# A change to a kernel

A Trainium2 kernel in raw Bass. Each change is traced through the code before it is run; then its result is given, and at the end why.

## The inputs

From the reference program:

~~~python
D_MODEL = 1024
BATCH = 1
SEQ = 512
DEPTH = 1
D_MIX = D_MODEL
D_REC = D_MIX // 2
D_ATT = D_MIX - D_REC
N_LRU_BLOCKS = 8
LRU_BLOCK = D_REC // N_LRU_BLOCKS
LRU_C = 8.0
CONV_WIDTH = 4
HEAD_DIM = 64
N_HEADS = D_ATT // HEAD_DIM
DILATED_PATTERNS = ((128, 1), (512, 4), (2048, 16))
ROPE_THETA = 10000.0
NORM_EPS = 1e-6
NEG_INF = -1e30
D_IN_PROJ = 2 * D_REC + 4 * D_ATT
SPLIT_IDX = (D_REC, 2 * D_REC, 2 * D_REC + D_ATT, 2 * D_REC + 2 * D_ATT, 2 * D_REC + 3 * D_ATT)
GRID_W = 64
CTX_LEN = 256
N_BRANCH = 3
BRANCH_WIDTH = D_MODEL // 2
POOL_WINDOWS = (2, 4, 8, 16)
POOL_GROUPS = len(POOL_WINDOWS)
POOL_GROUP_DIM = BRANCH_WIDTH // POOL_GROUPS
DIFF_HEAD_DIM = 64
DIFF_HEADS = BRANCH_WIDTH // (2 * DIFF_HEAD_DIM)
DIFF_V_DIM = 2 * DIFF_HEAD_DIM
DIFF_QK_WIDTH = DIFF_HEADS * 2 * DIFF_HEAD_DIM
DIFF_V_WIDTH = DIFF_HEADS * DIFF_V_DIM
ROPE_AXIS_FREQS = DIFF_HEAD_DIM // 4
Q_BLOCK = 128
RWKV_HEAD = 64
RWKV_HEADS = BRANCH_WIDTH // RWKV_HEAD
DECAY_LORA = 64
def setup_inputs(seed=0):
    out = dict(first_inputs(seed))
    for name, value in second_inputs(seed + 1).items():
        if name != "x":
            out[name + "_2"] = value
    return out
def setup_inputs(seed=0):
    import zlib
    import numpy as np
    out = dict(_drawn_inputs(seed))
    spreads = {}
    factors = {'conv_b': 3.531,
     'b_rg_a': 8.0,
     'b_rg_x': 8.0,
     'norm1_g_2': 4.24,
     'norm2_g_2': 3.234,
     'pool_scale_2': 3.405,
     'q_norm_g_2': 8.0,
     'k_norm_g_2': 8.0,
     'lambda_qk_2': 4.548,
     'subln_g_2': 27.596,
     'decay_w2_2': 6.55,
     'aaa_a0_2': 2.711,
     'aaa_a2_2': 3.628,
     'k_k_2': 22.417,
     'k_a_2': 3.399,
     'gn_w_2': 43.028,
     'gn_b_2': 64.0}
    for name, (base, spread) in spreads.items():
        noise = np.random.default_rng([zlib.crc32(name.encode()), seed]).standard_normal(out[name].shape)
        drawn = base * np.exp(spread * noise) if base else spread * noise
        out[name] = jnp.asarray(drawn.astype(out[name].dtype))
    for name, factor in factors.items():
        out[name] = (out[name] * factor).astype(out[name].dtype)
    return out
~~~

## The kernel

This version passes the check below. Parts that the changes do not touch are left out, as marked.

~~~python
import math
from contextlib import ExitStack
import numpy as np
import concourse.bass as bass
from concourse import mybir
F = mybir.dt.float32
I32 = mybir.dt.int32
U32 = mybir.dt.uint32
ALU = mybir.AluOpType
ACT = mybir.ActivationFunctionType
AX = mybir.AxisListType.X
D = 1024
S = 512
# ... lines 14 to 21 left out
NCOL = 53100
# ... lines 23 to 72 left out
    def wait_ge(self, *tokens):
        for sem, value in tokens:
            if value > self.seen.get(id(sem), 0):
                self.seen[id(sem)] = value
                self.e.wait_ge(sem, value)
# ... lines 78 to 184 left out
class Arena:
    def __init__(self, tile, n, top=0):
        self.t, self.n, self.top = tile, n, top
    def get(self, w, dt=None, **dims):
        a = self.t[:, self.top:self.top + w]
        self.top += w
        assert self.top <= self.n, (self.top, self.n)
        if dt is not None:
            a = a.bitcast(dt)
        if dims:
            names = " ".join(dims)
            a = a.rearrange(f"p ({names}) -> p {names}", **dims)
        return a
# ... lines 198 to 212 left out
class Stream:
    def __init__(self, bufs, counts, order):
        self.bufs, self.counts = bufs, counts
        self.slot = {c: n % len(bufs) for n, c in enumerate(order)}
        self.before = {c: order[n - len(bufs)] for n, c in enumerate(order) if n >= len(bufs)}
    def buf(self, c):
        return self.bufs[self.slot[c]]
    def count(self, c):
        return self.counts[self.slot[c]]
    def landed(self, c):
        return self.count(c)["w", c]
MAIN_CHUNKS = [0, 1, 2, 3, 6, 7, 8, 9, 10, 11, 4, 5, *range(14, 24), 12, 13, 24, 25, *range(26, 34), *range(40, 45)]
# ... lines 225 to 235 left out
def build(nc, T_):
# ... lines 237 to 253 left out
    with ctx:
        A_ = ctx.enter_context(nc.sbuf_tensor("arena", [128, NCOL], F))
        PSUM = ctx.enter_context(nc.psum_tensor("psum", [128, 8, 512], F))
        def sem(n):
            return ctx.enter_context(nc.semaphore(n))
        T, V, A, G, Y = Line(sem("s_pe"), False), Line(sem("s_dve"), True), Line(sem("s_act"), True), \
# ... lines 260 to 268 left out
        d_g1, d_n1, d_n3, d_tb, d_xd, d_br, d_rw, d_gn, d_i0, d_y0 = [
            dma(n) for n in ("g1", "n1", "n3", "tb", "xd", "br", "rw", "gn", "i0", "y0")]
        d_xb, d_re0, d_re1, d_rt, d_fd, d_sc, d_ix, d_rc = [
            dma(n) for n in ("xb", "re0", "re1", "rt", "fd", "sc", "ix", "rc")]
        d_xg, d_yo = [dma("xg0"), dma("xg1")], [dma("yo0"), dma("yo1")]
        d_xgo, d_yoo = [dma("xgo0"), dma("xgo1")], [dma("yoo0"), dma("yoo1")]
        d_sp, d_kr, d_gw = [dma(f"sp{i}") for i in range(3)], [dma("kr0"), dma("kr1")], [dma(f"gw{i}") for i in range(3)]
        d_b4 = [dma("b40"), dma("b41")]
        d_gs, d_gl = dma("gs"), [dma(f"gl{i}") for i in range(8)]
        d_y12, d_out = [dma(f"y12_{i}") for i in range(4)], dma("out")
        ar = Arena(A_, NCOL)
        wbufs = [ar.get(4096) for _ in range(3)]
        W = Stream(wbufs, [dma(f"w{i}") for i in range(3)], MAIN_CHUNKS)
        cst, par, eps = ar.get(NCONST), ar.get(NPARAM), ar.get(4)
        cs, lamc, iov, iovn = ar.get(256, k=8, v=32), ar.get(1), ar.get(16, I32), ar.get(1, I32)
        C = {n: cst[:, a:b] for n, (a, b) in CONSTS.items()}
        P = {n: par[:, a:b] for n, (a, b) in COLS.items()}
        ident, ones = C["ident"], C["ones"]
        mark0 = ar.top
        X, HT = ar.get(4096, t=4, d=1024), ar.get(4096, k=8, s=512)
        base = ar.top
        r0 = ar.get(4096)
        sg = r0[:, 0:24]
        bias = ar.get(512)
        mrow = [ar.get(512) for _ in range(3)]
        small1, sq1 = ar.get(64), ar.get(1024)
        mods = small1[:, 40:56]
        ht1 = [r0[:, 1024 * i:1024 * (i + 1)] for i in range(4)]
        XA, XC = ar.get(2064, m=4, s=516), ar.get(2048, m=4, s=512)
        dead = Arena(A_, 0, ar.top)
        GA, QT, KT = [ar.get(2048, m=4, s=512) for _ in range(3)]
        VN, GB = [ar.get(2048, t=4, s=512) for _ in range(2)]
        tm = [ar.get(512) for _ in range(6)]
        LNC = ar.get(LNC_N)
        COS, SIN = ar.get(512), ar.get(512)
        dead.n = ar.top
        lws, nbb, st1, nst = ar.get(32), ar.get(512), ar.get(64), ar.get(64)
        posb, ang, rk, ru = tm[0].bitcast(I32), tm[1], tm[2], tm[3]
        lw = [lws[:, 4 * i:4 * i + 4] for i in range(8)]
        wbd = r0[:, 0:1024]
        sl = [r0[:, 512 * i:512 * (i + 1)] for i in range(8)]
        Sb, Pb, PTb, YB = sl[0:2], [sl[2], sl[3], tm[3]], sl[4:6], sl[6:8]
        YBT = XA.rearrange("p m s -> p (m s)")[:, 0:2048].rearrange("p (m s) -> p m s", m=4)
        G1, np_, gsc, shc, n1, gs1, sh1, sq2 = [dead.get(1024) for _ in range(8)]
        msb, ht2 = [dead.get(1024) for _ in range(2)], [dead.get(1024) for _ in range(2)]
        CX = dead.get(2048, t=2, d=1024)
        HCT = r0[:, 0:2048].rearrange("p (k s) -> p k s", k=8)
        ar.top = base + 2048
        small = ar.get(64)
        mark2 = ar.top
        TB = ar.get(NROPE)
        RP = {n: TB[:, a:b] for n, (a, b) in ROPES.items()}
        PW, lqb, SUB = ar.get(512, g=4, d=128), ar.get(256), ar.get(512)
        mark3 = ar.top
        PP = ar.get(4 * 528, m=4, s=528)
        pt = [ar.get(528) for _ in range(2)]
        B0 = ar.get(2048, m=4, s=512)
        QD, KD, VD = ar.get(2048, m=4, s=512), ar.get(3072, m=4, s=768), ar.get(3072, t=6, s=512)
        tmd = [ar.get(512) for _ in range(4)]
        B1, st2 = ar.get(2048, m=4, s=512), ar.get(64)
        Pm2 = [ar.get(768) for _ in range(2)]
        over = Arena(A_, mark3 + 4 * 528 + 2 * 528 + 2048, mark3)
        Pm = [[over.get(768) for _ in range(2)] for _ in range(2)] + [Pm2]
        AT = [over.get(768) for _ in range(2)]
        ATN = [tmd[0], tmd[1]]
        ar.top = mark2
        R, K, VR = ar.get(2048, m=4, s=512), ar.get(3072, m=4, s=768), ar.get(3072, t=6, s=512)
        WL, AL, SG, KK = ar.get(768), ar.get(768), ar.get(512), ar.get(3072, m=4, s=768)
        YS = ar.get(2048, t=4, s=512)
        W2, A2, G2 = ar.get(512), ar.get(512), ar.get(512)
        mk_top = ar.top
        MK = ar.get(NMASK)
        IRK, COEF, STG, ka1 = ar.get(32, m=4, h=8), ar.get(32, t=4, h=8), ar.get(64), ar.get(4)
        MM = {n: MK[:, a:b] for n, (a, b) in MASKS.items()}
        mark4 = ar.top
        PR, vt, kt = [ar.get(772) for _ in range(2)], [ar.get(768) for _ in range(2)], [ar.get(768) for _ in range(2)]
        m01 = ar.get(16)
        ar.top = mark4
        GW, GBi, B2 = W2.rearrange("p (m s) -> p m s", m=4), A2.rearrange("p (m s) -> p m s", m=4), R
        def place(first, w, **dims):
            for r in (*first, ar):
# ... lines 350 to 369 stand in the diff
                parts = [rflat[:, 1536:2048], g_(512), g_(512)] if d == 0 else [rflat[:, 512 * i:512 * i + 512] for i in range(3)]
                self.own = [a.rearrange("p (m s) -> p m s", m=4) for a in parts]
                self.DD = [ar.get(8, m=4, c=2) for _ in range(3)]
                self.stg = STG[:, 32 * d:32 * d + 32]
                self.order = ([0, 1, 2, 3, 4, 5], [1, 0, 5, 4, 3, 2])[d]
                self.halves = ((0, 1), (1, 0))[d]
                self.bank, self.ybank, self.ring = (4 * d,), (1,), (4 * d + 2, 4 * d + 3)
                self.q = [self.ex.rearrange("p m s -> p (m s)"), (WL, AL)[d][:, 0:512]]
            def part(self, t, n, c):
                return (R[:, :, 128 * (c - 2):128 * (c - 1)], K[:, :, c4(c)], KK[:, :, c4(c)])[t] if n == 0 else self.own[t]
        c4 = lambda n: slice(128 * n, 128 * n + 128)
        recs = [Rec(d) for d in range(2)]
        GO, GP3 = ar.get(512), [ar.get(512, k=4, n=128) for _ in range(3)]
        b01_top = mark2 + 10240 + SMALL + 8192
        assert b01_top >= mark4
# ... lines 385 to 391 stand in the diff
        GI, TIx = [ar.get(32, U32, t=4, e=8) for _ in range(2)]
        TV = ar.get(32, t=4, e=8)
        RT = ar.get(4 * 36, t=4, e=36)
        EQ, LE, E1, E2, IN, RK, Q_, QP, DM = [ar.get(128, t=4, e=32) for _ in range(9)]
        EF, DF, Gg = [ar.get(8, t=4, e=2) for _ in range(3)]
        grp, sm_, pg, dif, exd, g1_, g2_ = [ar.get(4) for _ in range(7)]
        gex = ar.get(16, t=4, e=4)
        OVi, OVx, cnt, ov, o1, onesr = [ar.get(32) for _ in range(6)]
        EID, EB = ar.get(16), ar.get(32)
        SUM = ar.get(160, t=5, e=32)
        DI, TOK, IDX = ar.get(8, I32, t=4, e=2), ar.get(4, I32), ar.get(NB, I32)
        keep = ar.top
        assert keep == mark2 + 10240 + SMALL, keep - mark2 - 10240
        rowA, gs2, sh2, n2 = [ar.get(1024) for _ in range(4)]
        sq3 = n2
        WRT = ar.get(288, k=8, e=36)
        assert ar.top <= mk_top
        ar.top = mark2 + 2048
        ht3 = [ar.get(1024) for _ in range(4)]
        tt_ = [ar.get(512) for _ in range(2)]
        ar.top = mark2 + 8192
        YO = [ar.get(1024) for _ in range(2)]
        ar.top = keep
        rest = [ar.get(4096) for _ in range(2)]
        assert ar.top == b01_top
        ar.top += 4096
        rest += [ar.get(4096), HT.rearrange("p k s -> p (k s)")]
        ar.top = mark2
        XG = [ar.get(1024) for _ in range(2)]
        XT = [ar.get(1024, k=8, s=128) for _ in range(2)]
        SGm, AC = [ar.get(512) for _ in range(2)], [ar.get(512) for _ in range(2)]
        ACT_T = [ar.get(512, k=4, s=128) for _ in range(2)]
        rowC = ar.get(1024)
        assert ar.top <= mark2 + 8192
        j0 = len(MAIN_CHUNKS) % 3
        ebufs = [wbufs[j0], B01.rearrange("p b m s -> p (b m s)"), wbufs[(j0 + 1) % 3], wbufs[(j0 + 2) % 3], *rest]
        def used(n):
            return [c for p in range(n + 1) for c in [(p, q) for q in range(4 if p < n else 0)] + [(p - 1, q) for q in (4, 5) if p]]
        WE = Stream(ebufs, [dma(f"we{i}") for i in range(8)], used(NP))
        WO = Stream(ebufs[0:6], [dma(f"wo{i}") for i in range(6)], used(NO))
        y12 = [[ebufs[i // 2][:, 1024 * (2 * (i % 2) + j):1024 * (2 * (i % 2) + j + 1)] for j in range(2)] for i in range(4)]
        hl = lambda k: HT[:, k, :]
        hc = lambda k: HCT[:, k, :]
        wk = lambda c: W.buf(c).rearrange("p (k n) -> p k n", k=8)
        wq = lambda c: W.buf(c).rearrange("p (k n) -> p k n", k=4)
        q4 = lambda b: b.rearrange("p (q s) -> p q s", q=4)
        def load(c):
            if c in W.before:
                Y.wait_ge(T["w", W.before[c]])
            Y.dma(W.buf(c), T_["w"][c], W.count(c).up("w", c))
        def modulation_quarters(b, w, half_):
            for t in range(4):
                k = 4 * half_ + t
                T.mm(b[32 * t:32 * t + 32, :], cs[:, k, :], w[:, k, :], half_ == 0, half_ == 1)
        def modulation_row(j):
            T.wait_ge(V["cs"], W.landed(j), *ps.take(ALL8, "mr", j))
            for half_ in range(2):
                modulation_quarters(ps["mr", j], wk(j), half_)
            T.then_inc("w", j)
        def modulation_columns(j):
            T.wait_ge(A["mr", j], d_cst["cst"], *ps.take(ALL8, "mc", j))
            row, b = mrow[j % 3], ps["mc", j]
            for m in range(4):
                T.mm(b[:, m:m + 1], row[:, m * 128:(m + 1) * 128], C["pick"][:, 0:1], True, True)
            T.then_inc("mc", j)
        def turn8(name, n, h, ring):
            for half in range(2):
                T.wait_ge(*ps.take(ring, name, n, half))
                b = ps[name, n, half]
                for q in range(4):
                    T.tr(b[:, c4(q)], h[:, c4(4 * half + q)], ident)
                T.then_inc(name, n, half)
        def turn8_act(name, n, dst, i):
            A.wait_ge(T[name, n, 0])
            A.act(dst[:, 0:4, c4(i)], q4(ps[name, n, 0]), ACT.Copy).then_inc(name, n, 0)
            ps.free(A.last(), name, n, 0)
        def turn8_dve(name, n, dst, i):
            V.wait_ge(T[name, n, 1])
            V.cp(dst[:, 4:8, c4(i)], q4(ps[name, n, 1])).then_inc(name, n, 1)
            ps.free(V.last(), name, n, 1)
        def pre_sync():
            Y.dma(par, T_["params"], d_par.up("par"))
            Y.dma(cst, T_["consts"], d_cst.up("cst"))
            Y.dma(bias[0:18, :], T_["bias"], d_bias.up("bias"))
            load(0)
            load(1)
            Y.dma(X, x_in, d_x.up("x"))
# ... lines 479 to 554 left out
        def proj1_tensor():
# ... lines 556 to 561 left out
            for c, m in PROJ1:
                T.wait_ge(W.landed(c), *ps.take(ALL8, "p1", c, m))
# ... lines 564 to 574 left out
        def proj1_scalar():
# ... lines 576 to 578 left out
            for c, m in PROJ1:
# ... lines 580 to 591 left out
                else:
                    A.act(GB[:, m, :], b, ACT.Sigmoid).then_inc("gb", m)
        def proj1_vector():
# ... lines 595 to 624 left out
            for c, m in PROJ1:
# ... lines 626 to 629 left out
                if c in (7, 11):
                    g = (GA if c == 7 else GB)[:, m, :]
                    V.wait_ge(A["ga" if c == 7 else "gb", m])
# ... lines 633 to 639 left out
        def ada_tensor(j, q, ring):
            c, M = ada_chunk(j), ada_m(j)
            if q < 2:
                if q == 0:
                    T.wait_ge(W.landed(c), *ps.take(ring, "ada", j))
# ... lines 645 to 817 left out
        def att_vector():
# ... lines 819 to 823 left out
            for x in range(len(IT1) + 3):
# ... lines 825 to 835 left out
                if 0 <= x - 3 < len(IT1) and IT1[x - 3][1] == 7:
# ... lines 837 to 845 left out
                    V.wait_ge(A["gb", i])
                    V.tt(y, y, GB[:, i, :], ALU.mult).then_inc("yg", i)
# ... lines 848 to 853 left out
        def out1_sync():
# ... lines 855 to 857 left out
            Y.wait_ge(T["pv1", 31], V["yb", 3], A["yr", 3], *mods_stored(15))
            Y.dma(CX, ctx_in, d_n1.up("cx"))
            Y.dma(shc, row(1, 0), d_n1.up("shc"))
            Y.dma(gsc, row(1, 1), d_n1.up("gsc"))
            Y.dma(n1, T_["norm1_g_2"].partition_broadcast(128), d_n1.up("n1"))
            Y.dma(sh1, row(0, 0), d_n3.up("sh1"))
            Y.dma(gs1, row(0, 1), d_n3.up("gs1"))
# ... lines 865 to 872 left out
        def out1_tensor():
            T.wait_ge(V["yan"])
            for i in range(4):
                for hf in range(2):
                    T.wait_ge(W.landed(12 + hf), V["ybt", i], *ps.take(ALL8, "mix", i, hf))
# ... lines 878 to 971 left out
        def proj2_tensor():
# ... lines 973 to 987 left out
            for n, m in TILES2:
                c = CHUNK2[n]
                T.wait_ge(W.landed(c), *ps.take(ALL8, "p2", n, m))
# ... lines 991 to 1198 left out
        def gate_load(i):
            n, m, h_ = i // 16, i // 2 % 8, i % 2
            if i > 2:
                Y.wait_ge(T["gw", i - 3])
            src = T_["w"][34 + 2 * n + m // 4, :, 1024 * (m % 4) + 512 * h_:1024 * (m % 4) + 512 * h_ + 512]
            Y.dma(GP3[i % 3].rearrange("p k n -> p (k n)"), src, d_gw[i % 3].up(i))
        def proj3_sync():
            for c in (30, 31, 32, 33):
                load(c)
            Y.wait_ge(*end3())
# ... lines 1209 to 1214 left out
        def proj3_tensor():
# ... lines 1216 to 1230 left out
            for c, m, fi in TILES3:
                T.wait_ge(W.landed(c))
# ... lines 1233 to 1342 left out
        def rec_order():
            def slot(n):
# ... lines 1345 to 1358 left out
            for d in range(2):
                row = [("p1", 0, 0), ("p2", 0, 0), ("p3", 0, 0)]
                for n in range(7):
                    row += slot(n)
# ... lines 1363 to 1398 left out
        def rec_sync():
            Y.dma(idxd.rearrange("(r b) o -> r (b o)", b=NB), T_["zeros_i"], d_i0.up("i0"))
            Y.dma(ydv[:, NP:NB, :], T_["zeros"].unsqueeze(1).broadcast_to([128, NO, D]), d_y0.up("y0"))
            for j in range(24):
# ... lines 1403 to 1405 left out
                Y.wait_ge(A["gt", *GJ[j]])
                Y.dma(gd[j], GO, d_gs.up("gs", j))
# ... lines 1408 to 1461 left out
        def rec_tensor(step, d, n, h_, fin):
            B, c = recs[d], recs[d].order[n]
            GB, GK, AR, KNB, TT, ring = B.GB[n % 2], B.GK[n % 2], B.AR[n % 2], B.KNB[n % 2], B.TT[n % 2], B.ring
# ... lines 1465 to 1494 left out
            elif step == "ti":
                T.wait_ge(V["tt0", d, n], *ps.take(ring, "ti", d, n))
                for h in range(8):
                    for p in range(2):
                        T.mm(h8(ps["ti", d, n])[rows(p), h, :], TT[rows(p), h, :], MM["id64"][rows(p), :], True, True)
                T.then_inc("ti", d, n)
            elif step[0] == "x":
                lv = int(step[1])
                T.wait_ge(A["ti", d, n] if lv == 1 else V["tu", d, n, lv - 1], *ps.take(ring, "lx", d, n, lv))
                for h in range(8):
                    for p in range(2):
                        T.mm(h8(ps["lx", d, n, lv])[rows(p), h, :], GB[rows(p), h, 0:64], B.TI[rows(p), h, :], True, True)
                T.then_inc("lx", d, n, lv)
            elif step[0] == "u":
                lv = int(step[1])
                T.wait_ge(V["xb", d, n, lv], *ps.take(ring, "lu", d, n, lv))
                b = h8(ps["lu", d, n, lv])
                for h in range(8):
                    hh = slice(h, h + 1)
                    for p in range(2):
                        T.mm(b[rows(p), h, 32:64], B.XB[rows(p), h, :], half(TT[rows(p), hh, :], lv)[:, 0, :, 1 - d, :], True, True)
                    if lv < 5:
                        for p in range(2):
                            T.mm(b[rows(p), h, 0:32], TT[rows(p), h, :], half(B.XB[rows(p), hh, :], lv)[:, 0, :, d, :], True, True)
                T.then_inc("lu", d, n, lv)
            elif step == "a":
# ... lines 1521 to 1523 left out
                for m in range(4):
                    for q in range(2):
                        h = 2 * m + q
                        T.mm(b[rows(p ^ q), 64 * m:64 * m + 64], GK[rows(p), h, 0:64], VR[rows(p), c, h * 64:(h + 1) * 64],
# ... lines 1528 to 1535 left out
            elif step == "s":
                p = B.halves[h_]
                T.wait_ge(A["x0", d, n, h_], V["tu", d, n, 5])
                b = ps["x0", d, n, h_]
                for m in range(4):
                    for q in range(2):
                        h = 2 * m + q
                        T.mm(b[rows(p ^ q), 64 * m:64 * m + 64], TT[rows(p), h, :], B.X0[rows(p), h * 64:h * 64 + 64], True, True)
# ... lines 1544 to 1554 left out
            elif step == "y":
                if lat(d, n):
                    T.wait_ge(*ps.take(B.ybank, "y", d, n))
                    b, kept = ps["y", d, n], [B.MP[(2 * n + B.halves[p]) % 4] for p in range(2)]
                    for m in range(4):
# ... lines 1560 to 1562 left out
                        for q in range(2):
                            h, hs = 2 * m + q, slice(128 * m + 64 * q, 128 * m + 64 * q + 64)
                            for p in range(2):
                                T.mm(b[rows(p), hs], GK[rows(p), h, 64:128], VR[rows(p), c, hs], False, False)
                            for p in range(2):
                                T.mm(b[rows(p), hs], GB[rows(p), h, 64:128], B.SA[rows(p), hs], False, False)
# ... lines 1569 to 1580 left out
            else:
                T.mark("rend", d)
        def rec_scalar(step, d, n, h_, fin):
            B, c = recs[d], recs[d].order[n]
            if step == "p1":
                for k, (dst, b0) in enumerate(((B.sig, "w0"), (B.ag, "a0"))):
# ... lines 1587 to 1595 left out
            elif step == "p2":
                A.wait_ge(V["ls", d, n])
                for m in range(4):
                    A.act(B.e2[:, m, :], B.ag[:, m, :], ACT.Identity, scale=P["k_a"][:, m:m + 1], bias=ka1[:, m:m + 1])
# ... lines 1600 to 1604 left out
                L8, own_ = B.L.rearrange("p m (c t) -> p (m c) t", c=2), B.Lr[:, :, 1 - d:65 - d]
                A.act(own_, L8, ACT.Exp, scale=-KAPPA)
                A.act(B.ex, B.L, ACT.Exp, scale=KAPPA)
# ... lines 1608 to 1618 left out
            elif step == "ti":
# ... lines 1620 to 1622 left out
                A.act(B.TI, h8(ps["ti", d, n]), ACT.Copy).then_inc("ti", d, n)
# ... lines 1624 to 1646 left out
            elif step == "end":
                A.mark("rend", d)
        def rec_gpsimd():
            G.wait_ge(*end4())
            for d in range(2):
                for b in (*recs[d].GB, *recs[d].GK):
# ... lines 1653 to 1658 left out
            for n in range(1, 6):
                for d in range(2):
# ... lines 1661 to 1663 left out
                    for t in range(3):
                        if t or lat(d, n):
                            src, o = kd[t].rearrange("p (m s) -> p m s", m=4), 128 * c - (256 if t == 0 else 0)
                            G.dma(recs[d].own[t], src[:, :, o:o + 128], d_kr[d].up("kr", n, t))
# ... lines 1668 to 1670 left out
            for d in range(2):
                G.mark("rend", d)
        def rec_vector(step, d, n, h_, fin):
            B, c = recs[d], recs[d].order[n]
            GB, GK, AR, TT = B.GB[n % 2], B.GK[n % 2], B.AR[n % 2], B.TT[n % 2]
            lm = lambda dd, lv: bm(MM["lm%d" % dd][:, 64 * lv:64 * lv + 64], 8)
            flat = lambda a: a.rearrange("p m s -> p (m s)")
            if step == "p2":
                L, sig, back = flat(B.L), flat(B.sig), slice(None, None, (1, -1)[d])
# ... lines 1680 to 1682 left out
                V.scan(L[:, back], MM["rs%d" % d][:, back], sig[:, back]).then_inc("ls", d, n)
# ... lines 1684 to 1686 left out
                V.stt(B.ag, B.ag, -1.0, B.part(2, n, c), ALU.mult, ALU.mult)
                V.tt(B.e2, B.e2, B.part(1, n, c), ALU.mult)
            elif step == "p3":
# ... lines 1690 to 1694 left out
                V.tt(B.KB[:, 1], B.ag, B.ex, ALU.mult).then_inc("kb1", d, n)
                ar_ = lambda j: AR[:, :, j, :].rearrange("p m (c t) -> p m c t", c=2)
                lr = lambda o: B.Lr[:, :, o:o + 64].rearrange("p (m c) t -> p m c t", c=2)
                of = lambda a: a.rearrange("p m (c t) -> p m c t", c=2)
                if n == 1:
                    V.wait_ge(*spilled(), *first_read())
                V.tt(ar_(0), of(B.part(2, n, c)), lr(d), ALU.mult)
                if lat(d, n):
                    V.tt(ar_(1), of(B.part(0, n, c)), lr(1 - d), ALU.mult)
                V.then_inc("ar", d, n)
                V.tt(B.KB[:, 0], B.e2, B.ex, ALU.mult).then_inc("kb0", d, n)
                if lat(d, n):
                    V.tt(B.e2, B.e2, B.part(0, n, c), ALU.mult)
                V.mark("e2", d, n)
            elif step in ("g1", "g2"):
                nm, dst = (("b", GB), ("k", GK))[step == "g2"]
                w = wide3(d, n)
                if n > 1:
                    V.wait_ge(T["done", d, n - 2])
                for q in range(2):
                    V.wait_ge(T["g", d, n, nm, q])
                    V.pred(dst[:, q:8:2, 0:w], bm(MM["si%d" % d].bitcast(U32)[:, 0:w], 4), m4(ps["g", d, n, nm, q])[:, :, 0:w])
                    ps.free(V.last(), "g", d, n, nm, q)
                V.then_inc("g", d, n, nm)
                if step == "g1":
                    V.tt(TT, GB[:, :, 0:64], lm(1 - d, 0), ALU.mult)
                    V.tt(TT, TT, bm(MM["id64"], 8), ALU.add).then_inc("tt0", d, n)
                elif lat(d, n):
                    V.wait_ge(T["co", d, n])
                    if second(n):
                        V.tt(COEF[:, c - 2, :], COEF[:, c - 2, :], ps["co", d, n][:, 0:8], ALU.add)
                    else:
                        V.cp(COEF[:, c - 2, :], ps["co", d, n][:, 0:8])
                    ps.free(V.last(), "co", d, n)
            elif step[0] == "x":
                lv = int(step[1])
                V.wait_ge(T["lx", d, n, lv])
                if lv > 1 or n:
                    V.wait_ge(T["lu", d, n, lv - 1] if lv > 1 else T["lu", d, n - 1, 5])
                V.tt(B.XB, h8(ps["lx", d, n, lv]), lm(d, lv), ALU.mult).then_inc("xb", d, n, lv)
                ps.free(V.last(), "lx", d, n, lv)
            elif step[0] == "u":
                lv = int(step[1])
                b = h8(ps["lu", d, n, lv])
                V.wait_ge(T["lu", d, n, lv])
                if lv < 5:
                    o = half(B.TI, lv)[:, :, :, d, :]
                    V.tt(o, o, b[:, :, 0:32].rearrange("p h (b m) -> p h b m", m=1 << lv), ALU.add)
                o = half(TT, lv)[:, :, :, 1 - d, :]
                V.tt(o, o, b[:, :, 32:64].rearrange("p h (b m) -> p h b m", m=1 << lv), ALU.add).then_inc("tu", d, n, lv)
                ps.free(V.last(), "lu", d, n, lv)
            elif step == "a":
                if (n, h_) == (0, 0):
                    V.wait_ge(G["z", d])
                    V.zero(B.MP[0]).then_inc("mp", d, 0)
            elif step == "m":
                i = 2 * n + h_ + 1
                V.wait_ge(T["ms", d, n, h_])
                if i > 3:
                    V.wait_ge(T["done", d, i // 2 - 2])
                if i < 12:
                    V.tt(B.MP[i % 4], m4(ps["x0", d, n, h_][:, 256:512]), B.MP[(i - 1) % 4], ALU.add)
                    ps.free(V.last(), "x0", d, n, h_)
                    V.tt(B.MP[i % 4], B.MP[i % 4], bc(B.DD[n % 3][:, :, B.halves[h_]], 64), ALU.mult).then_inc("mp", d, i)
                else:
                    ps.free(T["ms", d, n, h_], "x0", d, n, h_)
            elif step == "y":
                if second(n):
                    V.wait_ge(T["y", d, n], A["y", c])
                    V.tt(YS[:, c - 2, :], YS[:, c - 2, :], ps["y", d, n], ALU.add)
                    ps.free(V.last(), "y", d, n)
                    fin[d, n] = finish_vector(d, n, c, B.q[n == 5], B.stg, T["y", d, n])
            elif step == "f":
                next(fin[d, n], None)
            elif step == "end":
                V.mark("rend", d)
        rend = lambda d: (T["rend", d], V["rend", d], A["rend", d], G["rend", d])
        def merge_sync():
            def gate(j):
                Y.dma(gt[j % 8], gd[j], d_gl[j % 8].up(j))
            Y.wait_ge(*rend(0), d_gs["gs", 23])
            for j in range(8):
# ... lines 1777 to 1782 stand in the diff
                gate(j)
                if j == 12:
                    load(43)
# ... lines 1786 to 1797 stand in the diff
            G.dma(gs2, mods2[0, 4096:5120].partition_broadcast(128), d_rt.up("gs"))
            G.dma(sh2, mods2[0, 3072:4096].partition_broadcast(128), d_rt.up("sh"))
            G.dma(n2, T_["norm2_g_2"].partition_broadcast(128), d_rt.up("n2"))
            G.dma(WRT, T_["w_router"].rearrange("(k p) e -> p k e", p=128), d_rt.up("wr"))
            G.dma(TOK, T_["tok"], d_rt.up("tok"))
        def merge_tensor(last):
            for n, m in GJ:
                cb = 40 + n
                T.wait_ge(d_b4[n]["w"] if n < 2 else W.landed(cb), *ps.take(BRBANK, "br", n, m))
                if m == 0:
                    T.wait_ge(*([d_re0["b0"], d_re1["b1"]] if n < 2 else [A["b2", c] for c in (2, 3, 4, 5)]))
                for k in range(4):
                    T.mm(ps["br", n, m], wq(cb)[:, k, c4(m)], br[n][:, k, :], k == 0, k == 3)
                T.then_inc("br", n, m)
                for g in last:
                    next(g, None)
                if m == 7:
                    T.mark("w", cb)
                if (n, m) == (1, 7):
                    T.mark("br0")
        def merge_scalar(last):
            A.wait_ge(*rend(0), *rend(1))
            for j, (n, m) in enumerate(GJ):
                A.wait_ge(d_gl[j % 8][j])
                A.act(gt[j % 8], gt[j % 8], ACT.Sigmoid).then_inc("sgt", n, m)
                for g in last:
                    next(g, None)
                if (n, m) == (1, 7):
                    A.mark("br0")
        def merge_vector(last):
            V.wait_ge(*rend(0), *rend(1))
            for j, (n, m) in enumerate(GJ):
                if (n, m) == (2, 0):
                    V.mark("br0")
                    V.wait_ge(T["br0"], A["br0"])
                    V.zero(onesr, value=1.0)
                    V.zero(GP, value=-3.0e38)
                    V.zero(SUM[:, 0, :])
                    V.zero(LE, value=-3.0e38)
                    V.wait_ge(d_rt["tok"])
                    V.stt(gs2, gs2, 1.0, n2, ALU.add, ALU.mult)
                gg = gt[j % 8]
                V.wait_ge(A["sgt", n, m], T["br", n, m])
                if n == 0:
                    V.tt(MG[:, m, :], gg, ps["br", n, m], ALU.mult)
                    ps.free(V.last(), "br", n, m)
                else:
                    V.tt(gg, gg, ps["br", n, m], ALU.mult)
                    ps.free(V.last(), "br", n, m)
                    V.tt(MG[:, m, :], MG[:, m, :], gg, ALU.add)
                V.then_inc("mg", n, m)
                for g in last:
                    next(g, None)
        def route_gpsimd():
            G.wait_ge(V["di"], d_i0["i0"], d_rt["tok"])
            for i in range(4):
                for j in range(2):
                    G.scatter(idxd, DI[:, i, j:j + 1], TOK[:, i:i + 1], d_sc.up(i, j))
            G.wait_ge(d_sc[3, 1])
            G.dma(IDX, idxd.rearrange("(r b) o -> r (b o)", b=NB), d_ix.up("ix"))
        def route_tensor():
            T.wait_ge(V["mg", 2, 7])
            for i in range(5):
                if i < 4:
                    for hf in range(2):
                        T.wait_ge(W.landed(43 + hf), *ps.take(ALL8, "ow", i, hf))
                        for k in range(8):
                            T.mm(ps["ow", i, hf], MG[:, k, c4(i)], wk(43 + hf)[:, k, :], k == 0, k == 7)
                        T.then_inc("ow", i, hf)
                        if i == 3:
                            T.mark("w", 43 + hf)
                if i:
                    T.wait_ge(V["h3", i - 1])
                    turn8("f4", i - 1, ht3[i - 1], ALL8)
                    T.wait_ge(A["f4", i - 1, 0], V["f4", i - 1, 1], d_rt["wr"], *ps.take(ALL8, "rt", i - 1))
                    for k in range(8):
                        T.mm(ps["rt", i - 1][:, 0:36], HT[:, k, c4(i - 1)], WRT[:, k, :], k == 0, k == 7)
                    T.then_inc("rt", i - 1)
            T.wait_ge(V["in"], *ps.take(ALL8, "rank"))
            b, flat = ps["rank"], lambda a: a.rearrange("p t e -> p (t e)")
# ... lines 1878 to 1989 left out
        def experts_sync():
            free = [T["w", MAIN_CHUNKS[-3]], T["w", 41], T["w", MAIN_CHUNKS[-2]], T["w", MAIN_CHUNKS[-1]],
                    T["rt", 3], T["rt", 3], T["ow", 3, 1], T["rt", 3]]
            for n, (p, q) in enumerate(used(NP)):
                Y.wait_ge(free[n] if n < 8 else T["we", WE.before[p, q]])
                chunk = 45 + 3 * (p + NP * (q % 2)) + q // 2
                Y.dma(WE.buf((p, q)), T_["w"][chunk], WE.count((p, q)).up("w", (p, q)))
# ... lines 1997 to 2003 left out
        def expert_enter_tensor(T, V, ps, p, j, W_):
            w = [W_.buf((p, 2 * j + s)).rearrange("p (k n) -> p k n", k=8) for s in range(2)]
# ... lines 2006 to 2018 left out
        def expert_leave_tensor(T, A, ps, p, W_):
            w = [W_.buf((p, 4 + s)).rearrange("p (k n) -> p k n", k=4) for s in range(2)]
# ... lines 2021 to 2088 left out
        def over_load(r, p, q):
            if (p, q) in WO.before:
                Y.wait_ge(oT["we", WO.before[p, q]])
            src = T_["w"][0] if Y.dry else T_["w"][bass.ds(r * 3 + (45 + q // 2), 1)][0]
            Y.dma(WO.buf((p, q)), src, WO.count((p, q)).up("w", (p, q)))
        def over_sync(e):
            Y.wait_ge(*end6())
            for p in range(NO + 1):
                r = [None if Y.dry else e.value_load(iov[0:1, j:j + 1], min_val=0, max_val=31) for j in (p, p + NO) if p < NO]
# ... lines 2098 to 2145 left out
        def tail_sync():
            for i in range(4):
                Y.wait_ge(tV["x3", i] if i % 2 else tG["x3", i])
                Y.dma(out_d[:, i, :], X[:, i, :], d_out.up(i))
            Y.wait_ge(d_out[3])
# ... lines 2151 to 2257 left out
        def sync_program(e):
            Y.begin(e, e is None)
# ... lines 2260 to 2270 left out
            else:
                seen = dict(Y.seen)
                Y.wait_ge(V["iov"])
# ... lines 2274 to 2276 left out
                Y.seen = seen
# ... lines 2278 to 2376 left out
        before = (t < s) if d == 0 else (t > s)
# ... lines 2378 to 2430 left out
~~~

## The check

Each version is built for the chip and then run in the instruction-level simulator with its race detector on. The run must end, and the outputs must be finite and agree with the reference within bounds. A version can fail by a data race, a semaphore race, a deadlock, NaN or inf, wrong values, a read of memory that it has not written, or a refusal by the build. The simulator fills memory that was never written with NaN and refuses most reads of bytes that still belong to an earlier tile.

## Change 1, to the kernel above

~~~diff
--- before.py
+++ after.py
@@ -350,20 +350,23 @@
                 if r.top + w <= r.n:
                     return r.get(w, **dims)
             raise AssertionError("no room")
-        own = [[Arena(A_, 12288, 4096)], [Arena(A_, 4096, 0), Arena(A_, mark0 + 4096, mark0), Arena(A_, base + 2048, base)]]
+        wb = lambda c: Arena(A_, 4096 * W.slot[c] + 4096, 4096 * W.slot[c])
+        own = [[wb(40), wb(42)], [wb(41), Arena(A_, mark0 + 4096, mark0), Arena(A_, base + 2048, base)]]
         rflat = R.rearrange("p m s -> p (m s)")
         class Rec:
             def __init__(self, d):
                 g_ = lambda w, **dims: place(own[d], w, **dims)
                 later = Arena(A_, mark2 + (2048, 10240)[d] + 3072, mark2 + (2048, 10240)[d])
                 self.Lr = ar.get(520, c=8, t=65)
-                self.GB, self.GK = [[g_(1024, h=8, n=128) for _ in range(2)] for _ in range(2)]
+                gb, gk = [g_(1024, h=8, n=128) for _ in range(2)]
                 self.AR = [g_(1024, m=4, j=2, s=128), later.get(1024, m=4, j=2, s=128)]
                 self.KB = g_(1024, j=2, m=4, s=128)
+                tt, self.TI, self.XB = [g_(512, h=8, n=64) for _ in range(3)]
+                self.sig = g_(512, m=4, s=128)
+                self.GB, self.GK = [[a, g_(1024, h=8, n=128)] for a in (gb, gk)]
                 self.KNB = [g_(1024, j=2, n=512), later.get(1024, j=2, n=512)]
-                self.TT = [g_(512, h=8, n=64) for _ in range(2)]
-                self.TI, self.XB = [g_(512, h=8, n=64) for _ in range(2)]
-                self.sig, self.ag, self.L = [g_(512, m=4, s=128) for _ in range(3)]
+                self.TT = [tt, g_(512, h=8, n=64)]
+                self.ag, self.L = [g_(512, m=4, s=128) for _ in range(2)]
                 self.e2, self.ex = self.sig, self.L
                 self.MP = [g_(256, m=4, v=64) for _ in range(4)]
                 self.X0, self.SA = later.get(512), later.get(512)
@@ -385,7 +388,7 @@
         ar.top = b01_top
         B01, MG = ar.get(4096, b=2, m=4, s=512), ar.get(4096, m=8, s=512)
         gt = [HT[:, i, :] for i in range(8)]
-        early = A_[:, mark2 + 2048:mark2 + 4096].rearrange("p (m s) -> p m s", m=4)
+        early = W.buf(42)[:, 0:2048].rearrange("p (m s) -> p m s", m=4)
         br = [early, B01[:, 1], B2]
         ar.top = mark2 + 10240
         GP, GM = [ar.get(32, t=4, e=8) for _ in range(2)]
@@ -1777,6 +1780,7 @@
                 gate(j)
             Y.wait_ge(*rend(1))
             Y.dma(B01[:, 1].rearrange("p m s -> p (m s)"), brd[1], d_re1.up("b1"))
+            Y.wait_ge(T["br", 0, 7])
             load(42)
             for j in range(8, 24):
                 Y.wait_ge(V["mg", *GJ[j - 8]])
@@ -1786,12 +1790,13 @@
                 if j == 20:
                     load(44)
         def merge_gpsimd():
-            G.wait_ge(*rend(0))
+            G.wait_ge(T["lu", 0, 5, 5], V["tu", 0, 5, 5])
             G.dma(early.rearrange("p m s -> p (m s)"), brd[0], d_re0.up("b0"))
             for c in (40, 41):
+                if c == 41:
+                    G.wait_ge(*rend(0), *rend(1))
                 G.wait_ge(T["w", W.before[c]])
                 G.dma(W.buf(c), T_["w"][c], d_b4[c - 40].up("w"))
-            G.wait_ge(*rend(1))
             G.dma(X.rearrange("p t d -> p (t d)"), xd, d_xb.up("x"))
             G.wait_ge(T["br0"], V["br0"], A["br0"])
             G.dma(rowA, mods2[0, 2048:3072].partition_broadcast(128), d_rt.up("rowA"))
~~~

### Trace

1. The diff, hunk by hunk.
   - Hunk 1: `own[0]` becomes the W slots of chunks 40 and 42. `own[1]` becomes the slot of 41, then X, then `base`. The order of `g_` calls changes.
   - Hunk 2: `early` moves from `mark2 + 2048` to `W.buf(42)[:, 0:2048]`.
   - Hunk 3: `merge_sync` gains `Y.wait_ge(T["br", 0, 7])` before `load(42)`.
   - Hunk 4: `merge_gpsimd` waits for `T["lu", 0, 5, 5]` and `V["tu", 0, 5, 5]` instead of `rend(0)`. Both rends now stand before chunk 41.

2. Slots. In `MAIN_CHUNKS`, 0 to 11 take positions 0-11, 14..23 take 12-21, 12 and 13 take 22-23, 24 and 25 take 24-25, 26..33 take 26-33, and 40..44 take 34-38. So 40 has slot 34 % 3 = 1, 41 has slot 2, 42 has slot 0, 43 slot 1, 44 slot 2. `before` is 31, 32, 33, 40, 41. `W.slot` and `W.buf` exist before the hunk uses them.

3. Placement for d = 0. `gb`, `gk`, `AR[0]`, `KB` are 4 × 1024 = 4096, exactly columns 4096..8192 (slot 1). `tt`, `TI`, `XB`, `sig` are 4 × 512, columns 0..2048 of slot 0. `GB[1]` and `GK[1]` take 2048..4096. `KNB[0]` 1024, `TT[1]` 512, `ag` 512 and `L` 512 go to `ar`: 2560. Before, `ar` took `TI`, `XB`, `sig`, `ag`, `L`: 5 × 512 = 2560. The total is unchanged.

4. Placement for d = 1. Slot 2 holds `gb`, `gk`, `AR[0]`, `KB`. X holds `tt`, `TI`, `XB`, `sig` and `GB[1]`, `GK[1]`: 4096. `base` holds `KNB[0]` 1024, `TT[1]` 512, `ag` 512: 2048. `L` goes to `ar`, as before: there `base` held `TI`, `XB`, `sig`, `ag`. No space refusal follows, and later addresses do not move.

5. Are the moved buffers still written before they are read under their names? Each is a fresh view with the same writer: A writes `B.sig` in p1 and `B.TI` in "ti", V writes `TT` and `XB`, G zeroes all of `(*recs[d].GB, *recs[d].GK)` after `end4()`, and that loop follows the list. `e2` is still `sig` and `ex` still `L`. Slot 0 was already rec memory, for d = 1, after chunk 33. The start waits of A and V are left out; the old placements used X, `base` and the same slots in the same phase. No new phase is entered.

6. What does the `early` DMA overwrite? It writes columns 0..2048: `TT[0]`, `TI`, `XB`, `sig` of d = 0. At n = 5, `TT = B.TT[1]`, which is in `ar`. `TI` is read last by the "x" step at lv 5; its last write is at lv 4, because of `if lv < 5`. `XB` is read last by `T.mm(b[rows(p), h, 32:64], B.XB...)` at lv 5, whose end is `T["lu", 0, 5, 5]`. The Trainium skill's TensorE page says matmuls start and complete in program order, so this increment covers earlier PE reads. These two buffers close.

7. `sig`, as `e2`, has its last V write before `V.mark("e2", d, n)` at n = 5. Its product feeds "co", which V awaits in g2 of n = 5: `V.wait_ge(T["co", d, n])`. A's `B.TI` write at n = 5 is awaited by the lv 1 "x". V's add into `TT` at lv 5 increments "tu", which G awaits. There is no n = 6 in `order`, so p1 does not refill `sig`. The finish for n = 5 uses `B.q[1]`, in `WL`, and the one for n = 4 uses `ex` = `L`, in `ar`. That is clear of both DMAs.

8. Chunk 40 now lands in slot 1 without `rend(0)`: over `GB[0]`, `GK[0]`, `AR[0]`, `KB`. At n = 5 the parity picks `GB[1]`, `GK[1]`, `AR[1]`; the first two are in columns 2048..4096 of slot 0 and the last in `later`. So steps a, s, y of n = 5 never touch slot 1.

9. Is n = 4 finished with `GB[0]`, `GK[0]` and `TT[0]` at that point? Steps "a", "s" and "y" of n = 4 read them. They must be issued on PE before "u5" of n = 5. The printed lines bound this: `SA` is single, so y(4) comes before s(5, 0), and s(5, 0) waits for `V["tu", 0, 5, 5]`. That puts y(4) before s(5, 0), not necessarily before lu(5, 5). The row is `for n in range(7): row += slot(n)`: seven slots for six chunks, meaning the state steps trail the inverse by one slot. State steps of n = 4 then share slot 5 with the ten x and u steps of n = 5. Their exact positions are in left-out lines. Nothing printed puts y(4) behind u5, so this stays open but without evidence of a race.

10. `KB` at n = 5: V writes it in p3, and PE reads it for the g products and for what becomes `KNB`. The g products precede "ti" and the chain up to lv 5, so they are covered. The place of the reads that make `KNB` is left out; they belong to the same preparation phase.

11. Is the source `brd[0]` complete? It comes from the branch outputs of the earlier phases, and G has already passed `end4()` in `rec_gpsimd`. The store lines are not printed. Nothing in rec is printed as writing `brd`.

12. Chunk 41 goes to slot 2, which d = 1 uses. G waits `*rend(0), *rend(1)` before it. The X load comes after, so it too is behind both rends. The merge order of n = 1 still goes through `d_b4[1]["w"]`.

13. `load(42)` overwrites all of slot 0: `early` and `GB[1]`, `GK[1]` of d = 0. Y has waited `rend(0)` and `rend(1)`, and now `T["br", 0, 7]`, the last of the eight m groups reading `early`. T's first br waits for `d_re0["b0"]`, so the DMA into `early` is also behind it. This closes both read and write.

14. Can the new Y wait hang? T's br(0, 0..7) needs `d_b4[0]`, `d_re0`, `d_re1["b1"]` and bank frees. `b1` is issued by Y before the new wait. The frees need `A["sgt", 0, m]`, whose gates 0..7 are loaded by Y before `rend(1)`. Chunk 40 comes from G and needs only rec progress. No gate j ≥ 8 is needed. Trips j = 8, 12, 20 follow afterwards, and `load(43)` waits `T["w", 40]`, marked at m = 7 of n = 0. No cycle exists.

15. G in the new order: `rec_gpsimd` marks `rend` for both d before the merge, so its later `*rend` wait is not circular. The names "lu" and "tu" with (0, 5, 5) are incremented by the existing `then_inc` lines. DMA semaphores keep their own counts.

16. Weighing. Space, hang, and `load(42)` close on printed lines. The riskiest access is the DMA of chunk 40, and of `early`, against the n = 4 reads of `GB[0]`, `GK[0]` and `TT[0]`. The parity split keeps n = 5 away, and in-order PE completion behind `T["lu", 0, 5, 5]` covers n = 4 if its y is issued earlier, as the one-slot lag suggests. The forecast is a pass, with a data race as the residual risk.

Verdict before the run: it passes the check (chance of passing: 70 in 100).

### Result

The version passed the check.

## Why change 1 passed

A near version failed with a data race:

~~~text
RaceCondition: Single-core race (core 0)
WRITE(arena) without proper synchronization with prior op WRITE(arena) that updates d_re0 to 16, but this WRITE only waited on d_re0 >= 0. Both are SDMA packets (numbered per (queue, engine) ring, over the whole run, in the order their producers registered them): prior is packets on SWDGE queue 0 (qPoolDynamic) engines 0,1,2,3,4,5,6,7,8,9,10,11,12,13,14,15 (#64 on engine 0); current is packets on HWDGE queue of SP (qSPDynamicHW) engines 0,1,2,3,4,5,6,7,8,9,10,11,12,13,14,15 (#127 on engine 0): different DMA queues, and nothing but a waited semaphore orders packets across queues. Remedy: wait t [cut]
[cut]
~~~

From that version to this one:

~~~diff
--- before.py
+++ after.py
@@ -1781,4 +1781,5 @@
             Y.wait_ge(*rend(1))
             Y.dma(B01[:, 1].rearrange("p m s -> p (m s)"), brd[1], d_re1.up("b1"))
+            Y.wait_ge(T["br", 0, 7])
             load(42)
             for j in range(8, 24):
~~~

The easiest place to break is slot 0. The change makes `early` equal to `W.buf(42)[:, 0:2048]`, and chunk 42 sits at position 36 of `MAIN_CHUNKS`, hence slot 0. Two DMAs now write the same columns: `G.dma(early..., brd[0], d_re0.up("b0"))` and Y's `load(42)`.

The near version had no `Y.wait_ge(T["br", 0, 7])`. Before `load(42)` the merge code on Y had waited for the rec ends, `d_gs["gs", 23]` and `T["w", 33]`, and none of them says that the `early` DMA landed. The message names that case: a WRITE on SP's queue against the Pool-queue WRITE that raises `d_re0` to 16, with `d_re0 >= 0` waited. The pair is therefore plain.

In the passing version T waits for `d_re0["b0"]` before the first n = 0 matmul and raises `("br", 0, 7)` after the last matmul that reads `br[0]`. The added wait therefore puts both the landing and all reads before `load(42)`. The rule is the message's, that only a waited semaphore orders packets across queues; the Trainium skill's DMA page agrees.

The early start of `early` and chunk 40 rests on the repacking: for d = 0 at n = 5, `GB[1]`, `GK[1]`, `TT[1]` and `AR[1]` lie outside the overwritten bytes, and `lu`/`tu` at level 5 end the use of `TI` and `XB`. The wait is acyclic, since gates 0 to 7, `b1` and chunk 40 do not depend on it.

On a chip. No chip run of this version is shown, and a pass in the simulator leaves that open.

The trace in hindsight. The forecast was right. Step 13 decided it: it tied `T["br", 0, 7]` to T's wait on `d_re0["b0"]` and covered both the write and the reads of `early`, the pair the near run reports. Step 14 rightly found no cycle. Steps 9 and 10 rested on left-out lines: the one-slot lag of the state steps was inferred from `range(7)`, and the reads behind `KNB` are not printed. Step 9 also leaves out n = 4's use of `AR[0]`. Step 7's link from `e2` to "co" and step 11's source `brd[0]` lean on unprinted lines as well. The pass settles these doubts for the simulator's race detector.

To carry over. When a staging view is moved into a stream buffer, check that the stream's next load waits for both the landing of the staging DMA and the last read of it; a wait on the last reader serves if that reader had waited for the DMA, directly or through another engine that had.
